# A change to a kernel

A Trainium2 kernel in raw Bass for eight cores. Each change is traced through the code before it is run; then its result is given, and at the end why.

## The inputs

From the reference program:

~~~python
D_MODEL = 2048
BATCH = 8
SEQ = 2048
DEPTH = 1
N_META = 16
D_RNN = D_MODEL
N_RNN_BLOCKS = 8
RNN_BLOCK = D_RNN // N_RNN_BLOCKS
CONV_WIDTH = 4
LRU_C = 8.0
LRU_MIN_RAD = 0.9
LRU_MAX_RAD = 0.999
HEAD_DIM = 64
N_Q_HEADS = D_MODEL // HEAD_DIM
N_KV_HEADS = N_Q_HEADS // 8
GROUP = N_Q_HEADS // N_KV_HEADS
D_ATTN = N_Q_HEADS * HEAD_DIM
D_KV = N_KV_HEADS * HEAD_DIM
WINDOW = 128
BLOCK = 128
ROPE_THETA = 10000.0
NEG_INF = -1e30
N_BRANCHES = 2
LN_EPS = 1e-5
DEEPNORM_ALPHA = (2.0 * DEPTH) ** 0.25
DEEPNORM_BETA = (8.0 * DEPTH) ** -0.25
OFF_GR = D_RNN
OFF_Q = 2 * D_RNN
OFF_K = OFF_Q + D_ATTN
OFF_V = OFF_K + D_KV
OFF_GA = OFF_V + D_KV
OFF_G = OFF_GA + D_ATTN
D_IN = OFF_G + N_BRANCHES * D_MODEL
kernel_name = "hybrid_rglru_swa_sink_gated_merge"
def setup_inputs(seed: int = 0) -> dict:
    key = jax.random.key(seed)
    ks = jax.random.split(key, 24)
    f32 = jnp.float32
    nrm = lambda k, shape, scale: jax.random.normal(k, shape, f32) * scale
    u = jax.random.uniform(ks[12], (DEPTH, D_RNN), f32, LRU_MIN_RAD, LRU_MAX_RAD)
    s_rad = u ** (1.0 / LRU_C)
    lru_lambda = jnp.log(s_rad) - jnp.log1p(-s_rad)
    return {
        "x": jax.random.normal(ks[0], (BATCH, SEQ, D_MODEL), f32),
        "meta_tokens": nrm(ks[1], (N_META, D_MODEL), 1.0),
        "ln_emb_g": 1.0 + nrm(ks[2], (D_MODEL,), 0.01),
        "ln_emb_b": nrm(ks[3], (D_MODEL,), 0.01),
        "w_in": nrm(ks[4], (DEPTH, D_MODEL, D_IN), D_MODEL ** -0.5),
        "b_in": nrm(ks[5], (DEPTH, D_IN), 0.01),
        "conv_w": nrm(ks[6], (DEPTH, CONV_WIDTH, D_RNN), CONV_WIDTH ** -0.5),
        "conv_b": nrm(ks[7], (DEPTH, D_RNN), 0.01),
        "w_ra": nrm(ks[8], (DEPTH, N_RNN_BLOCKS, RNN_BLOCK, RNN_BLOCK), RNN_BLOCK ** -0.5),
        "b_ra": nrm(ks[9], (DEPTH, D_RNN), 0.01),
        "w_ri": nrm(ks[10], (DEPTH, N_RNN_BLOCKS, RNN_BLOCK, RNN_BLOCK), RNN_BLOCK ** -0.5),
        "b_ri": nrm(ks[11], (DEPTH, D_RNN), 0.01),
        "lru_lambda": lru_lambda,
        "sinks": nrm(ks[13], (DEPTH, N_Q_HEADS), 0.5),
        "w_rnn_out": nrm(ks[14], (DEPTH, D_RNN, D_MODEL), D_RNN ** -0.5 * DEEPNORM_BETA),
        "w_attn_out": nrm(ks[15], (DEPTH, D_ATTN, D_MODEL), D_ATTN ** -0.5 * DEEPNORM_BETA),
        "w_o": nrm(ks[16], (DEPTH, D_MODEL, D_MODEL), D_MODEL ** -0.5 * DEEPNORM_BETA),
        "b_o": nrm(ks[17], (DEPTH, D_MODEL), 0.01),
        "ln_g": 1.0 + nrm(ks[18], (DEPTH, D_MODEL), 0.01),
        "ln_b": nrm(ks[19], (DEPTH, D_MODEL), 0.01),
    }
~~~

## The kernel

This version passes the check below. Parts that the changes do not touch are left out, as marked.

~~~python
import contextlib
import numpy as np
import ml_dtypes
import concourse.bass as bass
import concourse.mybir as mybir
from concourse.bass_utils import run_bass_kernel_spmd
F32 = mybir.dt.float32
BF16 = mybir.dt.bfloat16
AF = mybir.ActivationFunctionType
ALU = mybir.AluOpType
D = 2048
SEQ = 2048
NMETA = 16
NT = 1024
OFF_GR, OFF_Q, OFF_K, OFF_V, OFF_GA, OFF_G = 2048, 4096, 6144, 6400, 6656, 8704
D_IN = 12800
LN_EPS = 1e-5
ALPHA = 2.0 ** 0.25
RING = 4
MOVES = 12
KW = 128 + NT
BASE, END = 20608, 229368
TQ, TK, TGA, TGR, TMG = 32, 48, 50, 16, 66
CHUNKS = [((NMETA, 512), (NMETA + 512, 512)), ((0, 512), (512, 512))]
CHUNKS_M = [((0, 348), (348, 346), (694, 346)), ((0, 512), (512, 512))]
OFFS = (NMETA, 0)
class Signal:
    def __init__(self, sem, counts):
        self.sem = sem
        self.counts = counts
        self.n = 0
    def step(self, key, by=1):
        self.n += by
        self.counts[key] = self.n
        return by
    def at(self, key):
        return self.counts[key] if self.counts else 1
class Once:
    def __init__(self, e):
        self.e = e
        self.upto = {}
    def wait_ge(self, signal, key):
        v = signal.at(key)
        if v > self.upto.get(id(signal), 0):
            self.upto[id(signal)] = v
            self.e.wait_ge(signal.sem, v)
class Plan:
    def __init__(self):
        self.steps = []
        self.bank = {}
        self.slot = {}
        self.slot_before = {}
# ... lines 53 to 61 left out
        for ps in range(2):
            self.one(ps)
    def add(self, *step):
        self.steps.append(step)
    def use(self, b):
        self.clock += 1
        self.used[b] = self.clock
    def z(self, key, tile=None):
        b = min(self.zpool, key=lambda i: self.used[i])
        self.use(b)
        self.bank[key] = b
        if tile is not None:
            self.last_group[tile] = key
        self.add("z", key, tile)
    def s(self, key):
        self.sc += 1
        b = 3 + self.sc % 3
        self.use(b)
        self.bank[key] = b
    def w(self, tile, wide=False):
        i = self.wc % RING
        self.wc += 2 if wide else 1
        self.slot[tile] = i
        self.slot_before[tile] = [t for t in self.in_slot[i:i + 1 + wide] if t is not None]
        self.in_slot[i:i + 1 + wide] = [tile] * (1 + wide)
        self.add("w", tile)
    def number(self, what, key):
        n = self.nth.get(what, 0)
        self.nth[what] = n + 1
        self.nth[what, key] = n
    def move(self, key):
        if key[1] == "q":
            self.number("move", key)
        self.add("move", key)
    def rope(self, key, part):
        if part == 0:
            self.number("rope", key)
            early = [k for k in self.ropes if k[0] == key[0]] if key[1] == "k" or key[2] == 0 else None
            self.buf[key] = len(early) % 6 if early is not None else len(self.ropes) % 2
            self.buf_before[key] = ([k for k in self.ropes if self.buf[k] == self.buf[key]] or [None])[-1]
            self.ropes.append(key)
        self.add("rope", key, part)
        if part == 2:
            self.move(key)
    def one(self, ps):
        items = []
        pace = [0.0]
        def item():
            if items:
                items.pop(0)()
        def drain():
            while items:
                item()
        def pump():
            if not items and self.zpool == [0, 1]:
                self.zpool = [0, 1, 2, 6, 7]
            pace[0] += 0.57 if len(items) > 15 else (0.7, 0.72)[ps]
            while pace[0] >= 1.0:
                pace[0] -= 1.0
                item()
        def q_tiles(kh, p):
            for a in range(2):
                self.w((ps, "q", kh, p, a))
        def q_chunk(kh, p, c):
            for a in range(2):
                self.z((ps, "q", kh, p, c, a), (ps, "q", kh, p, a))
                self.rope((ps, "q", kh, p, c), a)
                if a == 1:
                    self.rope((ps, "q", kh, p, c), 2)
                ga_step()
                pump()
        def k_tiles():
            for a in range(2):
                self.w((ps, "k", a))
        def k_group(c, a):
            self.z((ps, "k", c, a), (ps, "k", a))
            self.rope((ps, "k", c), a)
            if a == 1:
                self.rope((ps, "k", c), 2)
        def k_chunk(c):
            for a in range(2):
                k_group(c, a)
        def v_block(b):
            self.z((ps, "v", b), (ps, "v"))
            self.add("v", (ps, "v", b))
        def attend(t):
            self.zpool = [0, 1]
            if t < 32:
                self.add("scores", (ps, t // 8, t % 8))
            if t > 0:
                self.add("weighted", (ps, (t - 1) // 8, (t - 1) % 8))
            if t < 32:
                self.add("mask", (ps, t // 8, t % 8))
            if t > 0:
                self.add("heads", (ps, (t - 1) // 8, (t - 1) % 8))
        waiting = [[], []]
        def ga_step(key=None):
            for k in waiting[1]:
                self.add("silu3", k)
            waiting[1] = waiting[0]
            for k in waiting[0]:
                self.add("silu2", k)
            waiting[0] = []
            if key is not None:
                self.add("silu1", key)
                waiting[0] = [key]
        def ga_tile(j, pieces=[]):
            tile = (ps, "ga", j)
            self.w(tile)
            for c in range(2):
                key = (ps, "ga", j, c)
                self.z(key, tile)
                self.number("ga", key)
                ga_step(key)
                pump()
                for piece in pieces[:2]:
                    conv(*piece)
                del pieces[:2]
        def xr_chunks(ft):
            self.add("halo", (ps, ft))
            tile = (ps, "xr", ft)
            self.w(tile)
            def one(c):
                key = (ps, "xr", ft, c)
                self.z(key, tile)
                self.add("xr", key)
                ga_step()
                pump()
            return [lambda c=c: one(c) for c in range(len(CHUNKS_M[ps]))]
        def xr_tile(ft):
            for f in xr_chunks(ft):
                f()
        def conv(ft, *parts):
            for part in parts or range(5):
                self.add("conv", (ps, ft), part)
# ... lines 197 to 218 left out
        def gr_tile(ft):
            tile = (ps, "gr", ft)
            self.w(tile)
            for c in range(2):
                key = (ps, "gr", ft, c)
                self.z(key, tile)
                self.number("gr", key)
                self.add("gr", key)
        def mg_chunks(which, c):
            tile = (ps, "mg", which, c)
            self.w(tile)
            def one(h):
                self.z((ps, "mg", which, c, h), tile)
                self.add("mg", (ps, "mg", which, c, h))
            return [lambda h=h: one(h) for h in range(2)]
        def y_tile(which, c):
            tile = (ps, "y", which, c)
            self.w(tile)
            for h in range(2):
                key = (ps, "y", which, c, h)
                self.z(key, tile)
                self.add("y", key)
# ... lines 241 to 255 left out
                if 10 <= s <= 17:
                    self.add("emb", s - 10)
                    if s - 8 < 8:
                        self.add("x_again", (ps, "e", s - 8))
            w0 = 20 if ps == 0 else 12
            if w0 <= s < w0 + 8:
                self.add("wo", (ps, (s - w0) // 4, (s - w0) % 4))
        def turn(step):
            if ps == 0 and 13 <= step <= 20:
                self.add("emb_turn", step - 13)
        self.zpool = [0, 1, 2, 6, 7] if ps == 0 else [0, 1, 2, 3, 4, 5, 6, 7]
        if ps == 0:
            self.add("start", 0)
            self.add("stats", 0)
            self.add("root", 0)
            self.add("normal", 0)
            self.add("stats", 1)
            self.add("root", 1)
            self.add("normal", 1)
            self.add("stats", 2)
            for bi in range(9):
                for g in range(3):
                    self.s((ps, "t", bi, g))
                    self.add("turn", (bi, g))
                self.add("leave", (bi, 0))
                if 1 <= bi < 8:
                    self.add("root", bi + 1)
                if bi + 2 < 9:
                    self.add("normal", bi + 2)
                if bi + 3 < 9:
                    self.add("stats", bi + 3)
                self.add("leave", (bi, 1))
                self.add("leave", (bi, 2))
                if bi >= 3:
                    v_block(bi - 3)
                self.s((ps, "t", bi, 3))
                self.add("turn", (bi, 3))
                self.add("leave", (bi, 3))
                if bi == 0:
                    self.add("meta_h", 0)
                if bi == 3:
                    self.z((ps, "vm"), (ps, "v"))
                    self.add("vm", (ps, "vm"))
                if bi == 3:
                    self.add("tables", 0)
                    k_tiles()
                if bi == 6:
                    q_tiles(0, 0)
                if bi >= 7:
                    k_group(0, bi - 7)
            self.zpool = [0, 1, 2, 3, 4, 5, 6, 7]
            v_block(6)
            v_block(7)
            v_block(8)
            k_chunk(1)
            self.add("consts", 0)
            self.add("fixed", 0)
            q_chunk(0, 0, 0)
            k_chunk(2)
            q_chunk(0, 0, 1)
            self.add("values", 0)
            q_tiles(0, 1)
            q_chunk(0, 1, 0)
            q_chunk(0, 1, 1)
            self.add("carry", 0)
        else:
# ... lines 322 to 402 left out
        def out(tb, cg):
            self.z((ps, "o", tb, cg))
            self.add("o", (ps, "o", tb, cg))
# ... lines 406 to 408 left out
        for tb in range(3):
            out(tb, 2)
            out(tb, 3)
            self.add("final", (ps, tb))
            if ps == 0 and tb == 0:
                self.add("h_again", 0)
        for tb in range(3, 8):
# ... lines 416 to 418 left out
def build_program():
    plan = Plan()
    counts = {}
    emit(plan, counts)
    return emit(plan, counts)
def emit(plan, counts):
    nc = bass.Bass("TRN2", target_bir_lowering=False)
    def din(name, shape, dt=F32):
        return nc.dram_tensor(name, list(shape), dt, kind="ExternalInput").ap()
# ... lines 428 to 446 left out
    out_d = nc.dram_tensor("out", [SEQ, D], F32, kind="ExternalOutput").ap()
    r_d = nc.dram_tensor("r_s", [SEQ, D], F32, kind="Internal").ap()
    ht_d = nc.dram_tensor("ht_s", [128, 16, NT], BF16, kind="Internal").ap()
    sbuf = nc.alloc_sbuf_tensor_at("s_all", [128, (END - BASE) // 4], F32, offset=BASE)[:]
    def sb(shape, dt, off):
        n = int(np.prod(shape)) * (2 if dt == BF16 else 4)
        assert BASE <= off and off + n <= END and off % 32 == 0, (off, n)
        w0, cnt = (off - BASE) // 4, int(np.prod(shape))
        v = sbuf[:, w0:w0 + (n + 3) // 4]
# ... lines 456 to 464 left out
    def bump(shape, dt):
        n = int(np.prod(shape)) * (2 if dt == BF16 else 4)
        t = sb(shape, dt, top[0])
        top[0] += (n + 31) // 32 * 32
        return t
    cst = bump([516], F32)
    cstb = bump([704], BF16)
    cln = bump([160], F32)
    identf, ge_c, be_c = cln[:, 0:128], cln[:, 128:144], cln[:, 144:160]
    bin_c, convw, convb = cst[:, 0:100], cst[:, 100:164], cst[:, 164:180]
    hbra, hbri, lam, bv_bc = cst[:, 180:196], cst[:, 196:212], cst[:, 212:228], cst[:, 228:484]
# ... lines 476 to 484 left out
    rs_all = bump([17], F32)
    stats = [bump([4, 6], F32) for i in range(2)]
    sums = [bump([4, 6], F32) for i in range(3)]
    smean = [bump([4], F32) for i in range(2)]
    KTP = bump([4, 128], BF16)
    VtP = bump([2, 4, 64], BF16)
    KM = bump([4, 64], BF16)
    VM = bump([4, 64], BF16)
# ... lines 493 to 502 left out
    FE = F0 + (END - F0) // 32 * 32
    regs = [HT0, OG0]
    HT = [sb([16, NMETA + NT], BF16, HT0), sb([16, NT], BF16, OG0)]
    OG = [sb([16, NT], BF16, OG0), sb([16, NT], BF16, HT0)]
    AT = sb([16, NT], BF16, AT0)
    MX = sb([16, NT], BF16, MX0)
# ... lines 509 to 519 left out
    KT = sb([4, KW], BF16, F0 + 20736)
    Vt = sb([10, 4, 64], BF16, F0 + 29952)
    PT = [[sb([2, 512], BF16, F0 + 35072 + 4096 * i + 2048 * j) for j in range(2)] for i in range(2)]
    lts = [sb([512], F32, F0 + 43264), sb([512], F32, F0 + 18688)]
    KX = sb([4, 8, 192], BF16, AT0)
    MKX = sb([4, 8, 128], BF16, AT0 + 12288)
    VX = [sb([8, 4, 64], BF16, AT0 + 20480 + 4096 * i) for i in range(2)]
    ogt = sb([512], F32, F0 + 16640)
    WX = NMETA + NT
    xr = sb([2, 3 + WX], F32, MX0)
    xc = sb([2, WX], F32, MX0 + 8352)
    xcb = sb([2, WX], BF16, MX0 + 16672)
    s1b = [sb([512], F32, MX0 + 20832 + 2048 * i) for i in range(2)]
    tr = [sb([WX], F32, MX0 + 24928), sb([WX], F32, F0 + 4160)]
    ti = [sb([WX], F32, F0 + 8320 * i) for i in range(2)]
    a2 = sb([2, WX], F32, F0 + 4160 * 3)
    tAB = [sb([NT], F32, FE - 8192), sb([NT], F32, FE - 4096)]
    G2, B2 = sb([D], F32, F0), sb([D], F32, F0 + 8192)
    xj = [sb([D], F32, F0 + 16384 + 8192 * i) for i in range(2)]
    hj = sb([D], BF16, F0 + 32768)
    wo01 = sb([2, 16, 512], BF16, F0)
    wo23 = [sb([2, 16, 512], BF16, regs[i]) for i in range(2)]
    ry = [sb([D], F32, AT0 + 8192 * i) for i in range(3)]
    LG, LB = sb([D], F32, AT0 + 24576), sb([D], F32, FE - 8192)
    psum = nc.alloc_psum_tensor("ps", [128, 4096], F32)[:]
    BK = [psum[:, 512 * i:512 * i + 512] for i in range(8)]
    SM, SX = psum[:, 1024:2048], psum[:, 2048:3072]
    with contextlib.ExitStack() as st:
        def signal(name):
            return Signal(st.enter_context(nc.semaphore(name)), counts.setdefault(name, {}))
        pe_z = signal("pe_dense_done")
        pe_t = signal("pe_turned")
        pe_s = signal("pe_scores_done")
        pe_o = signal("pe_heads_done")
        act_root = signal("act_root")
        act_h = signal("act_h_written")
        act_z = signal("act_dense_read")
        act_p = signal("act_probabilities")
        act_r = signal("act_reciprocal")
        act_silu = signal("act_silu")
        act_gate = signal("act_gate")
        act_decay = signal("act_decay")
        act_const = signal("act_const")
        act_stg = signal("act_stage_full")
        dve_init = signal("dve_init")
        dve_stat = signal("dve_stats")
        dve_norm = signal("dve_normal")
        dve_v = signal("dve_v_written")
        dve_rope = signal("dve_rope")
        dve_mask = signal("dve_masked")
        dve_head = signal("dve_heads_out")
        dve_silu = signal("dve_silu")
        dve_carry = signal("dve_carry")
        dve_conv = signal("dve_conv")
        dve_u = signal("dve_u")
        dve_scan = signal("dve_scan")
        dve_gr = signal("dve_rnn_out")
        dve_y = signal("dve_merged")
        dve_res = signal("dve_residual")
        dve_emb = signal("dve_embedded")
        dve_o = signal("dve_output")
        x_in = [signal(f"x_in{i}") for i in range(4)]
        c_in = {n: signal("in_" + n) for n in ("cln", "sink", "cst", "cstb", "cos0", "sin0", "cos1", "sin1", "wvf", "gain", "bias", "shift")}
        w_in = [signal(f"w_in{i}") for i in range(RING)]
        wg_in = [signal(f"wg_in{i}") for i in range(2)]
# ... lines 585 to 594 left out
        def move_of(key):
            return keys_in[key[0]][key[2]] if key[1] == "k" else moved[plan.nth["move", key] % MOVES]
        def x_block(bi):
            if bi == 0:
                return meta_d, NMETA, 0, 16
            b = bi - 1
            return x_d[b * 128:b * 128 + 128, :], 128, NMETA + b * 128, b
        def wide_v(ps):
            return wv_f if ps == 0 else wv2[plan.slot[1, "v"] // 2]
        def wait_weights(w, tile):
            if tile == (0, "v"):
                w.wait_ge(c_in["wvf"], 0)
            else:
                w.wait_ge(w_in[plan.slot[tile]], tile)
        def k_chunk_of(ps, token):
            return [i for i, (a, n) in enumerate(CHUNKS_M[ps]) if a <= token + OFFS[ps] < a + n][0]
        def move_keys(w, e, key):
            ps = key[0]
            sig, d = move_of(key), ab[plan.buf[key]]
            cs, n = CHUNKS_M[ps][key[2]]
            c1 = 128 + cs - OFFS[ps]
            w.wait_ge(dve_rope, key + (5,))
            if ps == 1:
                w.wait_ge(pe_z, (0, "o", 7, 3))
            for kh in range(4):
                for a in range(2):
                    for half in range(2):
                        r0 = half * 64 + a * 32
                        e.dma_start(out=KT[r0:r0 + 32, kh, c1:c1 + n], in_=d[kh * 32:kh * 32 + 32, a, 0:n]).then_inc(sig.sem, sig.step(key, 16))
        def tensor_program(e):
            w = Once(e)
            freed = {}
            def h_ready(ps, c1, kc):
                if ps == 0:
                    bi = max(0, (c1 - NMETA + 127) // 128)
                    w.wait_ge(act_h, (bi, 3))
                elif kc % 4 == 0:
                    w.wait_ge(h_in[kc // 4], 0)
            def take(b):
                for signal_, key in freed.get(b, ()):
                    w.wait_ge(signal_, key)
            def dense(key, tile):
                ps, kind = key[:2]
                b = plan.bank[key]
                bank = BK[b]
                if kind in ("q", "k", "ga", "xr", "gr", "mg"):
                    c = key[-2] if kind in ("q", "k") else key[-1]
                    cs, n = (CHUNKS_M if kind in ("k", "xr") else CHUNKS)[ps][c]
                    wt = wz[plan.slot[tile]]
                    wait_weights(w, tile)
                    take(b)
                    for kc in range(16):
                        h_ready(ps, cs + n, kc)
                        mm = e.matmul(bank[:, 0:n], lhsT=wt[:, kc, :], rhs=HT[ps][:, kc, cs:cs + n], start=kc == 0, stop=kc == 15)
                    mm.then_inc(pe_z.sem, pe_z.step(key))
                    if kind in ("q", "k"):
                        freed[b] = [(dve_rope, key + ("sin",))]
                    else:
                        freed[b] = [{"ga": (dve_silu, key + (1,)), "gr": (dve_gr, key + (2,))}.get(kind, (act_z, key))]
                elif kind == "y":
                    which, c, h = key[2:]
                    wt, src = wz[plan.slot[tile]], (AT, OG[ps])[which]
                    wait_weights(w, tile)
                    take(b)
                    if which:
                        w.wait_ge(dve_silu, (ps, "ga", 15, 1, 4))
                    else:
                        w.wait_ge(dve_gr, (ps, "gr", 15, 1, 2))
                    for kc in range(16):
                        mm = e.matmul(bank, lhsT=wt[:, kc, :], rhs=src[:, kc, 512 * h:512 * h + 512], start=kc == 0, stop=kc == 15)
                    mm.then_inc(pe_z.sem, pe_z.step(key))
                    freed[b] = [(dve_y, key)]
                elif kind == "v":
                    blk = key[2]
# ... lines 669 to 672 left out
                    take(b)
                    for kc in range(16):
                        h_ready(ps, c1, kc)
                        mm = e.matmul(bank[r0:r0 + t1 - t0, 0:256], lhsT=HT[ps][:, kc, c0:c1], rhs=wide_v(ps)[:, kc, :], start=kc == 0, stop=kc == 15)
                    mm.then_inc(pe_z.sem, pe_z.step(key))
                    freed[b] = [(dve_v, key)]
                elif kind == "vm":
                    wait_weights(w, tile)
                    w.wait_ge(dve_carry, "meta_h")
                    take(b)
                    for kc in range(16):
                        mm = e.matmul(bank[0:80, 0:256], lhsT=hTm[:, kc, :], rhs=wide_v(ps)[:, kc, :], start=kc == 0, stop=kc == 15)
                    mm.then_inc(pe_z.sem, pe_z.step(key))
                    freed[b] = [(dve_v, key)]
                else:
                    tb, cg = key[2:]
                    wo = wo01[:, cg] if cg < 2 else wo23[ps][:, cg - 2]
                    take(b)
                    for kc in range(16):
                        w.wait_ge(dve_y, (ps, "mx", kc, tb // 4))
                        if kc % 4 == 0:
                            w.wait_ge(wo_in[kc // 4], (ps, cg, kc // 4))
                        mm = e.matmul(bank, lhsT=MX[:, kc, tb * 128:tb * 128 + 128], rhs=wo[:, kc, :], start=kc == 0, stop=kc == 15)
                    mm.then_inc(pe_z.sem, pe_z.step(key))
                    freed[b] = [(dve_o, key)]
            for kind, *rest in plan.steps:
                key = rest[0]
                if kind == "z":
                    dense(key, rest[1])
                elif kind == "turn":
                    bi, g = key
                    n = x_block(bi)[1]
                    b = plan.bank[0, "t", bi, g]
                    w.wait_ge(c_in["cln"], 0)
                    w.wait_ge(dve_norm, (bi, 2))
                    take(b)
                    for j in range(4):
                        kc = 4 * g + j
                        mm = e.transpose(out=BK[b][:, j * 128:j * 128 + n], in_=xn[bi % 3][0:n, kc * 128:kc * 128 + 128], identity=identf[0:n, 0:n])
                    mm.then_inc(pe_t.sem, pe_t.step((bi, g)))
                    freed[b] = [(act_h, (bi, g))]
                elif kind == "scores":
                    ps, kh, n = key
                    q, q0 = Qg[kh % 2], n * 128
                    for p in range(2):
                        mk = (ps, "q", kh, p, n // 4)
                        w.wait_ge(move_of(mk), mk)
                    for c in range(len(CHUNKS_M[ps])):
                        w.wait_ge(move_of((ps, "k", c)), (ps, "k", c))
                    w.wait_ge(dve_carry, ("keys", ps))
                    w.wait_ge(act_const, ("meta keys", ps))
                    for half in range(2):
                        r0 = 64 * half
                        take(2 + half)
                        e.matmul(BK[2 + half].rearrange("p (a b) -> p a b", a=4), lhsT=KT[r0:r0 + 64, kh, q0 + 64:q0 + 192], rhs=q[r0:r0 + 64, :, q0:q0 + 128],
                                 start=True, stop=True).then_inc(pe_s.sem, pe_s.step(key + ("m",)))
                        freed[2 + half] = [(act_p, key + (0,))]
                    for j in range(2):
                        for half in range(2):
                            r0 = 64 * half
                            take(4 + half)
                            mm = e.matmul(BK[4 + half].rearrange("p (a b) -> p a b", a=4)[:, :, 64 * j:64 * j + 64],
                                          lhsT=KX[r0:r0 + 64, kh, n, 64 * (1 - j):64 * (1 - j) + 128],
                                          rhs=q[r0:r0 + 64, :, q0 + 64 * j:q0 + 64 * j + 64], start=True, stop=True)
                    mm.then_inc(pe_s.sem, pe_s.step(key + ("x",)))
                    for half in range(2):
                        freed[4 + half] = [(act_p, key + (1,))]
                elif kind == "weighted":
                    ps, kh, n = key
# ... lines 742 to 748 left out
                    for b, den in ((7, 1), (6, 0)):
                        take(b)
                        for half in range(2):
                            e.matmul(BK[b][64 * half:64 * half + 64, :], lhsT=(sum_m0 if alone else sum_m) if den else Vt[:, n + 1, kh, :], rhs=pm[:, half, :],
                                     start=True, stop=False)
                        for j in range(2):
                            for half in range(2):
                                mm = e.matmul(BK[b][64 * half:64 * half + 64, :].rearrange("p (a b) -> p a b", a=4)[:, :, 64 * j:64 * j + 64],
                                              lhsT=(sum_x1 if j else sum_x00 if alone else sum_x0) if den else VX[j][:, n, kh, :],
                                              rhs=px[:, half, :, 64 * j:64 * j + 64], start=False, stop=j == 1)
                        mm.then_inc(pe_o.sem, pe_o.step((ps, kh, n, den)))
                    freed[7] = [(act_r, (ps, kh, n, 0))]
                    freed[6] = [(dve_head, (ps, kh, n, 1))]
                elif kind == "gate":
                    ps, _, ft, gi, c = key
                    nb, f2 = ft // 2, ft % 2
                    cs, n = CHUNKS_M[ps][c]
                    b = plan.bank[key]
                    w.wait_ge(wg_in[nb % 2], (ps, nb))
                    w.wait_ge(dve_conv, (ps, 2 * nb + 1))
                    take(b)
                    for kc in range(2):
                        mm = e.matmul(BK[b][:, 0:n], lhsT=wg[nb % 2][:, gi, kc, f2 * 128:f2 * 128 + 128], rhs=xcb[:, kc, cs:cs + n], start=kc == 0, stop=kc == 1)
                    mm.then_inc(pe_s.sem, pe_s.step(key))
                    freed[b] = [(act_gate, key)]
                elif kind == "emb_turn":
                    w.wait_ge(dve_emb, (key, "h"))
                    for g in range(2):
                        take(6 + g)
                        v = BK[6 + g].bitcast(BF16)
                        for j in range(8):
                            mm = e.transpose(out=v[:, j * 128:j * 128 + 128], in_=hj[:, (8 * g + j) * 128:(8 * g + j + 1) * 128], identity=identb)
                        mm.then_inc(pe_t.sem, pe_t.step(("emb", key, g)))
                        freed[6 + g] = [(act_stg, (key, g))]
        def scalar_program(e):
            w = Once(e)
            loaded = [""]
            def table(name):
                if loaded[0] != name:
                    loaded[0] = name
                    e.preload_act_table_set(name)
            for kind, *rest in plan.steps:
                key = rest[0]
                if kind == "root":
                    n, slot = x_block(key)[1], x_block(key)[3]
                    table("sqrt_and_others")
                    w.wait_ge(dve_init, "eps")
                    w.wait_ge(dve_stat, (key, 4))
                    e.activation(out=rs_all[0:n, slot:slot + 1], in_=mv_all[0:n, slot, 1:2], func=AF.Sqrt, bias=eps_t[0:n, :]).then_inc(act_root.sem, act_root.step(key))
                elif kind == "leave":
                    bi, g = key
                    n, col0 = x_block(bi)[1:3]
                    w.wait_ge(pe_t, (bi, g))
                    for j in range(4):
                        kc = 4 * g + j
                        a = e.activation(out=HT[0][:, kc, col0:col0 + n], in_=BK[plan.bank[0, "t", bi, g]][:, j * 128:j * 128 + n], func=AF.Identity,
                                         scale=ge_c[:, kc:kc + 1], bias=be_c[:, kc:kc + 1])
                    a.then_inc(act_h.sem, act_h.step((bi, g)))
                elif kind == "consts":
                    table("natural_log_exp_and_others")
                    w.wait_ge(c_in["sink"], 0)
                    w.wait_ge(c_in["cst"], 0)
                    e.activation(out=cl[:], in_=lam, func=AF.Exp, scale=-1.0).then_inc(act_const.sem, act_const.step("exp"))
                    w.wait_ge(act_const, "exp")
                    e.activation(out=cl[:], in_=cl[:], func=AF.Ln, bias=one_t[:]).then_inc(act_const.sem, act_const.step("ln"))
                elif kind == "tables" and key == 1:
                    table("natural_log_exp_and_others")
                elif kind == "move" and key[1] == "k" and key not in ((0, "k", 0), (0, "k", 1)):
                    move_keys(w, e, key)
                elif kind == "fixed":
                    if key == 0:
                        w.wait_ge(dve_norm, (8, 2))
                    else:
                        for tb in range(5, 8):
                            w.wait_ge(y_out[tb % 3], (0, tb))
                        w.wait_ge(dve_o, (0, 7, 3))
                    w.wait_ge(c_in["cstb"], 0)
                    e.activation(out=MKX[:].rearrange("p a b c -> p (a b) c"), in_=mask_x.unsqueeze(1).broadcast_to([128, 32, 128]), func=AF.Identity).then_inc(
                        act_const.sem, act_const.step(("masks", key)))
                    w.wait_ge(dve_v, (0, "vm"))
                    vm = VM[:].unsqueeze(1)
# ... lines 830 to 833 left out
                elif kind == "carry":
                    w.wait_ge(dve_carry, "meta keys")
                    e.activation(out=KX[:, :, :, 64:128], in_=KM[:].unsqueeze(2).broadcast_to([128, 4, 8, 64]), func=AF.Identity).then_inc(
                        act_const.sem, act_const.step(("meta keys", key)))
                    w.wait_ge(c_in["sink"], 0)
                    w.wait_ge(act_const, ("masks", key))
                    for j in range(2):
# ... lines 841 to 854 left out
                elif kind == "weighted":
# ... lines 856 to 858 left out
                    if n >= 2 or kh > 0:
                        w.wait_ge(dve_head, (ps, kh, n - 2, 1) if n >= 2 else (ps, kh - 1, n + 6, 1))
                    e.activation(out=lt, in_=BK[7], func=AF.Ln).then_inc(act_r.sem, act_r.step((ps, kh, n, 0)))
                    w.wait_ge(act_r, (ps, kh, n, 0))
                    e.activation(out=lt, in_=lt, func=AF.Exp, scale=-1.0).then_inc(act_r.sem, act_r.step((ps, kh, n, 1)))
# ... lines 864 to 871 left out
                elif kind == "xr":
# ... lines 873 to 877 left out
                    else:
                        w.wait_ge(pe_s, (ps, 2, 7, "x"))
                    e.activation(out=xr[:, ft % 2, 3 + cs:3 + cs + n], in_=BK[plan.bank[key]][:, 0:n], func=AF.Identity, bias=bin_c[:, ft:ft + 1]).then_inc(
                        act_z.sem, act_z.step(key))
                elif kind == "gate":
# ... lines 883 to 894 left out
                    if ft >= 2:
                        w.wait_ge(dve_scan, (ps, ft - 2, 1)) if gi == 0 else w.wait_ge(dve_gr, (ps, "gr", ft - 2, 1, 1))
                    e.activation(out=((tr, ti)[gi][f2])[:, cs:cs + n], in_=BK[plan.bank[key]][:, 0:n], func=AF.Tanh, scale=0.5,
                                 bias=(hbra, hbri)[gi][:, ft:ft + 1]).then_inc(act_gate.sem, act_gate.step(key))
                elif kind == "decay":
# ... lines 900 to 915 left out
                elif kind == "roots":
                    ps, nb = key
                    W = OFFS[ps] + NT
# ... lines 919 to 922 left out
                elif kind == "gr":
# ... lines 924 to 927 left out
                    if i >= 2:
                        w.wait_ge(dve_gr, i - 2)
                    e.activation(out=s1b[i % 2], in_=BK[plan.bank[key]], func=AF.Tanh, scale=0.5, bias=hbin_c[:, TGR + ft:TGR + ft + 1]).then_inc(
                        act_z.sem, act_z.step(key))
                elif kind == "mg":
# ... lines 933 to 938 left out
                    else:
                        w.wait_ge(dve_head, (ps, 3, 7, 1))
                    e.activation(out=tAB[which][:, 512 * h:512 * h + 512], in_=BK[plan.bank[key]], func=AF.Tanh, scale=0.5, bias=hbin_c[:, t:t + 1]).then_inc(
                        act_z.sem, act_z.step(key))
                elif kind == "emb_turn":
                    if key > 0:
                        w.wait_ge(h_out, key - 1)
                    for g in range(2):
                        w.wait_ge(pe_t, ("emb", key, g))
                        e.activation(out=stg[:, 8 * g:8 * g + 8, :], in_=BK[6 + g].bitcast(BF16).rearrange("p (a b) -> p a b", a=8), func=AF.Identity).then_inc(
                            act_stg.sem, act_stg.step((key, g)))
                elif kind == "emb":
# ... lines 951 to 965 left out
        def vector_program(e):
            w = Once(e)
            def block_stats(x, n, st_, mv, sig, key):
                for j in range(4):
                    e.bn_stats(out=st_[0:n, j, :], in_=x[0:n, j * 512:(j + 1) * 512]).then_inc(sig.sem, sig.step((key, j)))
                w.wait_ge(sig, (key, 3))
                e.bn_aggr(out=mv, in_=st_[0:n].rearrange("p a b -> p (a b)")).then_inc(sig.sem, sig.step((key, 4)))
            def v4(a):
                return a.rearrange("p (a b) -> p a b", a=4)
            def normalise(ps, tb, h, nh):
                m, c0, c1 = smean[tb % 2], D * h // nh, D * (h + 1) // nh
                v = ry[tb % 3][:, c0:c1]
                w.wait_ge(dve_o, (ps, tb, "rstd"))
                e.scalar_tensor_tensor(out=v, in0=v, scalar=m[:, 0:1], in1=LG[:, c0:c1], op0=ALU.subtract, op1=ALU.mult).then_inc(
                    dve_o.sem, dve_o.step((ps, tb, h, "c")))
                w.wait_ge(dve_o, (ps, tb, h, "c"))
                e.scalar_tensor_tensor(out=v, in0=v, scalar=m[:, 3:4], in1=LB[:, c0:c1], op0=ALU.mult, op1=ALU.add).then_inc(
                    dve_o.sem, dve_o.step((ps, tb, h)))
            for kind, *rest in plan.steps:
                key = rest[0]
                if kind == "start":
                    e.memset(eps_t[:], LN_EPS)
                    e.memset(one_t[:], 1.0).then_inc(dve_init.sem, dve_init.step("eps"))
                    for t in (halo, hlast, VM, KM, hTm):
                        e.memset(t[:], 0.0).then_inc(dve_init.sem, dve_init.step("init"))
                elif kind == "stats":
                    _, n, _, slot = x_block(key)
                    w.wait_ge(x_in[key % 4], key)
                    if key >= 2:
                        w.wait_ge(dve_stat, (key - 2, 4))
                    block_stats(xb[key % 4], n, stats[key % 2], mv_all[0:n, slot, :], dve_stat, key)
                elif kind == "normal":
                    _, n, _, slot = x_block(key)
                    r = rs_all[0:n, slot:slot + 1]
                    w.wait_ge(act_root, key)
                    e.reciprocal(out=r, in_=r).then_inc(dve_norm.sem, dve_norm.step((key, 1)))
                    if key >= 3:
                        w.wait_ge(pe_t, (key - 3, 3))
                    w.wait_ge(dve_stat, (key, 4))
                    w.wait_ge(dve_norm, (key, 1))
                    e.tensor_scalar(out=xn[key % 3][0:n, :], in0=xb[key % 4][0:n, :], scalar1=mv_all[0:n, slot, 0:1], scalar2=r,
                                    op0=ALU.subtract, op1=ALU.mult).then_inc(dve_norm.sem, dve_norm.step((key, 2)))
                elif kind == "meta_h":
                    w.wait_ge(act_h, (0, 3))
                    w.wait_ge(dve_init, "init")
                    e.tensor_copy(out=hTm[:, :, 0:16], in_=HT[0][:, :, 0:16])
                    e.tensor_copy(out=hTm[:, :, 64:80], in_=HT[0][:, :, 0:16]).then_inc(dve_carry.sem, dve_carry.step("meta_h"))
                elif kind == "v":
                    ps, _, b = key
                    w.wait_ge(pe_z, key)
                    w.wait_ge(c_in["cst"], 0)
                    r0, r1 = 64 if b == 0 else 0, 64 if b == 8 else 128
                    e.tensor_tensor(out=Vt[r0:r1, b + 1, :, :], in0=v4(BK[plan.bank[key]][r0:r1, 0:256]), in1=v4(bv_bc[r0:r1]), op=ALU.add).then_inc(dve_v.sem, dve_v.step(key))
                elif kind == "vm":
                    w.wait_ge(pe_z, key)
                    w.wait_ge(c_in["cst"], 0)
                    w.wait_ge(dve_init, "init")
                    for half in range(2):
                        r0 = half * 64
                        e.tensor_tensor(out=VM[r0:r0 + 16, :, :], in0=v4(BK[plan.bank[key]][r0:r0 + 16, 0:256]), in1=v4(bv_bc[r0:r0 + 16]),
                                        op=ALU.add).then_inc(dve_v.sem, dve_v.step(key))
                elif kind == "rope":
                    ps, c, part = key[0], key[-1], rest[1]
                    cs, n = (CHUNKS_M if key[1] == "k" else CHUNKS)[ps][c]
                    t = TK if key[1] == "k" else TQ + 4 * key[2] + 2 * key[3]
                    i = plan.nth["rope", key]
                    t1, t2, t3, t4 = [r[:, 0:n] for r in rt]
                    cos, sin = cosT[:, cs:cs + n], sinT[:, cs:cs + n]
                    if part < 2:
                        z, bias = BK[plan.bank[key + (part,)]][:, 0:n], bin_c[:, t + part:t + part + 1]
                        if part == 0:
                            w.wait_ge(c_in["cst"], 0)
                            w.wait_ge(c_in["cos" + str(ps)], 0)
                            w.wait_ge(c_in["sin" + str(ps)], 0)
                            if i >= 1:
                                w.wait_ge(dve_rope, i - 1)
# ... lines 1042 to 1107 left out
                elif kind == "heads":
# ... lines 1109 to 1113 left out
                    if kh in (0, 3):
                        e.tensor_tensor(out=dst, in0=v4(BK[6]), in1=v4(lt), op=ALU.mult).then_inc(dve_head.sem, dve_head.step(key + (1,)))
                    else:
                        if n > 0 or kh > 1:
                            w.wait_ge(dve_head, (ps, kh, n - 1, 2) if n > 0 else (ps, kh - 1, 7, 2))
                        e.tensor_tensor(out=ogt, in0=BK[6], in1=lt, op=ALU.mult).then_inc(dve_head.sem, dve_head.step(key + (1,)))
                        w.wait_ge(dve_head, key + (1,))
                        w.wait_ge(dve_silu, (ps, "ga", 4 * kh + 3, n // 4, 3))
                        e.tensor_tensor(out=dst, in0=v4(ogt), in1=dst, op=ALU.mult).then_inc(dve_head.sem, dve_head.step(key + (2,)))
                elif kind == "silu1":
# ... lines 1124 to 1126 left out
                    if nth >= 2:
                        w.wait_ge(dve_silu, nth - 2)
                    e.tensor_scalar(out=gz[i], in0=BK[plan.bank[key]], scalar1=bin_c[:, TGA + j:TGA + j + 1], scalar2=-80.0, op0=ALU.add, op1=ALU.max).then_inc(
                        dve_silu.sem, dve_silu.step(key + (1,)))
                elif kind == "silu3":
# ... lines 1132 to 1203 left out
                elif kind == "gr":
                    ps, _, ft, c = key
                    cs, n = CHUNKS[ps][c]
                    i = plan.nth["gr", key]
                    s, zb = s1b[i % 2], BK[plan.bank[key]]
                    w.wait_ge(act_z, key)
                    w.wait_ge(dve_scan, (ps, ft, 1))
# ... lines 1211 to 1219 left out
                elif kind == "y":
# ... lines 1221 to 1223 left out
                    w.wait_ge(pe_z, key)
                    e.scalar_tensor_tensor(out=d, in0=d, scalar=1.0, in1=BK[plan.bank[key]], op0=ALU.add, op1=ALU.mult).then_inc(dve_y.sem, dve_y.step(key))
                    if which == 0:
                        w.wait_ge(dve_y, key)
# ... lines 1228 to 1234 left out
                elif kind == "res_consts":
                    w.wait_ge(c_in["gain"], ("r", key))
                    e.tensor_scalar(out=G2[:], in0=G2[:], scalar1=ALPHA, scalar2=None, op0=ALU.mult).then_inc(dve_res.sem, dve_res.step((key, "g")))
                    w.wait_ge(c_in["bias"], ("r", key))
                    w.wait_ge(c_in["shift"], key)
                    e.scalar_tensor_tensor(out=B2[:], in0=B2[:], scalar=ALPHA, in1=xj[0][:], op0=ALU.mult, op1=ALU.add).then_inc(dve_res.sem, dve_res.step((key, "b")))
                elif kind == "res":
# ... lines 1242 to 1248 left out
                elif kind == "emb":
# ... lines 1250 to 1253 left out
                    if key >= 2:
                        w.wait_ge(dve_emb, (key - 2, 4))
                    block_stats(x, 128, stats[key % 2], mv_all[:, slot, :], dve_emb, key)
                    w.wait_ge(act_root, ("emb", key))
                    e.reciprocal(out=rs, in_=rs).then_inc(dve_emb.sem, dve_emb.step((key, "r")))
                    w.wait_ge(dve_emb, (key, "r"))
                    w.wait_ge(c_in["gain"], ("e", 0))
                    e.scalar_tensor_tensor(out=x[:], in0=x[:], scalar=mv_all[:, slot, 0:1], in1=G2[:], op0=ALU.subtract, op1=ALU.mult).then_inc(dve_emb.sem, dve_emb.step((key, "c")))
                    w.wait_ge(dve_emb, (key, "c"))
                    w.wait_ge(c_in["bias"], ("e", 0))
                    if key > 0:
                        w.wait_ge(pe_t, ("emb", key - 1, 1))
                    e.scalar_tensor_tensor(out=hj[:], in0=x[:], scalar=rs, in1=B2[:], op0=ALU.mult, op1=ALU.add).then_inc(dve_emb.sem, dve_emb.step((key, "h")))
                elif kind == "o":
# ... lines 1268 to 1272 left out
                    w.wait_ge(pe_z, key)
                    e.scalar_tensor_tensor(out=y, in0=BK[plan.bank[key]], scalar=0.5, in1=y, op0=ALU.mult, op1=ALU.add).then_inc(dve_o.sem, dve_o.step(key))
                    w.wait_ge(dve_o, key)
                    e.bn_stats(out=sums[tb % 3][:, cg, :], in_=y).then_inc(dve_o.sem, dve_o.step((ps, tb, cg, "s")))
                elif kind == "final":
# ... lines 1278 to 1284 left out
                    e.reciprocal(out=m[:, 3:4], in_=m[:, 3:4]).then_inc(dve_o.sem, dve_o.step((ps, tb, "rstd")))
                    w.wait_ge(c_in["gain"], ("o", ps))
                    w.wait_ge(c_in["bias"], ("o", ps))
                    if (ps, tb) != (0, 7):
                        nh = 4 if (ps, tb) == (1, 7) else 1
# ... lines 1290 to 1293 left out
        def gpsimd_program(e):
            w = Once(e)
            for kind, *rest in plan.steps:
                key = rest[0]
                if kind == "start":
                    w.wait_ge(x_in[1], 1)
                    e.dma_start(out=wv_f[:], in_=w_v_d).then_inc(c_in["wvf"].sem, c_in["wvf"].step(0, 16))
                    w.wait_ge(x_in[6 % 4], 6)
                elif kind == "w":
# ... lines 1303 to 1309 left out
                    else:
# ... lines 1311 to 1313 left out
                        e.dma_start(out=wz[i][:], in_=src).then_inc(w_in[i].sem, w_in[i].step(key, 16))
                elif kind == "tables" and key == 1:
                    w.wait_ge(pe_z, (0, "o", 7, 3))
                    e.dma_start(out=cosT[:, 0:NT], in_=cos_d[:, NMETA + NT:NMETA + 2 * NT]).then_inc(c_in["cos1"].sem, c_in["cos1"].step(0, 16))
                    e.dma_start(out=sinT[:, 0:NT], in_=sin_d[:, NMETA + NT:NMETA + 2 * NT]).then_inc(c_in["sin1"].sem, c_in["sin1"].step(0, 16))
                elif kind == "wg":
                    ps, nb = key
# ... lines 1321 to 1342 left out
        def sync_program(e):
            w = Once(e)
            def load_x(bi):
                src, n = x_block(bi)[:2]
                e.dma_start(out=xb[bi % 4][0:n, :], in_=src).then_inc(x_in[bi % 4].sem, x_in[bi % 4].step(bi, 16))
            def load(name, key, dst, src):
                e.dma_start(out=dst, in_=src).then_inc(c_in[name].sem, c_in[name].step(key, 16))
            for kind, *rest in plan.steps:
                key = rest[0]
                if kind == "start":
                    load_x(0)
                    load("cln", 0, cln, cln_d)
                    load_x(1)
                    for j in range(2):
# ... lines 1357 to 1437 left out
                elif kind == "h_again":
                    w.wait_ge(h_out, 7)
                    w.wait_ge(pe_z, (0, "y", 1, 15, 1))
                    for q in range(4):
                        e.dma_start(out=HT[1][:, 4 * q:4 * q + 4, :], in_=ht_d[:, 4 * q:4 * q + 4, :]).then_inc(h_in[q].sem, h_in[q].step(0, 16))
                elif kind == "stored" or kind == "final" and key != (0, 7):
                    ps, tb = key
# ... lines 1445 to 1466 left out
        def _(e):
            tensor_program(e)
        @block.scalar
        def _(e):
            scalar_program(e)
        @block.vector
        def _(e):
            vector_program(e)
        @block.gpsimd
        def _(e):
            gpsimd_program(e)
        @block.sync
        def _(e):
            sync_program(e)
    return nc
def _host_layout(inp):
# ... lines 1483 to 1530 left out
    common = {
# ... lines 1532 to 1545 left out
        "cos_t": np.ascontiguousarray(np.tile(np.cos(ang).astype(f), (4, 1))),
        "sin_t": np.ascontiguousarray(np.tile(np.sin(ang).astype(f), (4, 1))),
# ... lines 1548 to 1556 left out
def kernel(**inputs):
    nc = build_program()
    maps = _host_layout(inputs)
    res = run_bass_kernel_spmd(nc, maps, core_ids=list(range(8)))
    out = np.stack([np.asarray(r["out"], dtype=np.float32) for r in res.results], axis=0)
    return out
~~~

## The check

Each version is built for the chip and then run in the instruction-level simulator with its race detector on. The run must end, and the outputs must be finite and agree with the reference within bounds. A version can fail by a data race, a semaphore race, a deadlock, NaN or inf, wrong values, a read of memory that it has not written, or a refusal by the build. The simulator fills memory that was never written with NaN and refuses most reads of bytes that still belong to an earlier tile. The race detector takes semaphore waits and drains, with what follows from them, as order. Queue order serves between TensorE's matmuls and transposes, except in the row-tile case below; on another engine it does not order a compute instruction's write after an earlier compute instruction's read, whatever the distance. It also counts as data races, when nothing orders them, two engines on one PSUM bank and 32-partition quadrant, reads included; two matmuls from different row tiles of one tiling mode into one bank and quadrant; and two Pool instructions in which different Q7 cores both read or both write the same 16 partitions, the cores being counted from each operand's start partition. A wait on an engine's compute instruction covers its earlier compute instructions. Most reads of SBUF or PSUM bytes last written under another tensor's name are refused, padding included.

## Change 1, to the kernel above

~~~diff
--- before.py
+++ after.py
@@ -280,10 +280,6 @@
                 self.add("leave", (bi, 0))
                 if 1 <= bi < 8:
                     self.add("root", bi + 1)
-                if bi + 2 < 9:
-                    self.add("normal", bi + 2)
-                if bi + 3 < 9:
-                    self.add("stats", bi + 3)
                 self.add("leave", (bi, 1))
                 self.add("leave", (bi, 2))
                 if bi >= 3:
@@ -291,6 +287,10 @@
                 self.s((ps, "t", bi, 3))
                 self.add("turn", (bi, 3))
                 self.add("leave", (bi, 3))
+                if bi + 2 < 9:
+                    self.add("normal", bi + 2)
+                if bi + 3 < 9:
+                    self.add("stats", bi + 3)
                 if bi == 0:
                     self.add("meta_h", 0)
                 if bi == 3:
@@ -553,6 +553,7 @@
         pe_o = signal("pe_heads_done")
         act_root = signal("act_root")
         act_h = signal("act_h_written")
+        dve_h = signal("dve_h_written")
         act_z = signal("act_dense_read")
         act_p = signal("act_probabilities")
         act_r = signal("act_reciprocal")
@@ -628,6 +629,7 @@
                 if ps == 0:
                     bi = max(0, (c1 - NMETA + 127) // 128)
                     w.wait_ge(act_h, (bi, 3))
+                    w.wait_ge(dve_h, bi)
                 elif kc % 4 == 0:
                     w.wait_ge(h_in[kc // 4], 0)
             def take(b):
@@ -710,7 +712,7 @@
                         kc = 4 * g + j
                         mm = e.transpose(out=BK[b][:, j * 128:j * 128 + n], in_=xn[bi % 3][0:n, kc * 128:kc * 128 + 128], identity=identf[0:n, 0:n])
                     mm.then_inc(pe_t.sem, pe_t.step((bi, g)))
-                    freed[b] = [(act_h, (bi, g))]
+                    freed[b] = [(act_h, (bi, g))] + ([(dve_h, bi)] if g == 3 else [])
                 elif kind == "scores":
                     ps, kh, n = key
                     q, q0 = Qg[kh % 2], n * 128
@@ -799,7 +801,7 @@
                     bi, g = key
                     n, col0 = x_block(bi)[1:3]
                     w.wait_ge(pe_t, (bi, g))
-                    for j in range(4):
+                    for j in range(2 if g == 3 else 4):
                         kc = 4 * g + j
                         a = e.activation(out=HT[0][:, kc, col0:col0 + n], in_=BK[plan.bank[0, "t", bi, g]][:, j * 128:j * 128 + n], func=AF.Identity,
                                          scale=ge_c[:, kc:kc + 1], bias=be_c[:, kc:kc + 1])
@@ -1005,8 +1007,19 @@
                     w.wait_ge(dve_norm, (key, 1))
                     e.tensor_scalar(out=xn[key % 3][0:n, :], in0=xb[key % 4][0:n, :], scalar1=mv_all[0:n, slot, 0:1], scalar2=r,
                                     op0=ALU.subtract, op1=ALU.mult).then_inc(dve_norm.sem, dve_norm.step((key, 2)))
+                elif kind == "leave" and key[1] == 3:
+                    bi, g = key
+                    n, col0 = x_block(bi)[1:3]
+                    w.wait_ge(c_in["cln"], 0)
+                    w.wait_ge(act_h, (bi, g))
+                    for j in (2, 3):
+                        kc = 4 * g + j
+                        a = e.tensor_scalar(out=HT[0][:, kc, col0:col0 + n], in0=BK[plan.bank[0, "t", bi, g]][:, j * 128:j * 128 + n], scalar1=ge_c[:, kc:kc + 1],
+                                            scalar2=be_c[:, kc:kc + 1], op0=ALU.mult, op1=ALU.add)
+                    a.then_inc(dve_h.sem, dve_h.step(bi))
                 elif kind == "meta_h":
                     w.wait_ge(act_h, (0, 3))
+                    w.wait_ge(dve_h, 0)
                     w.wait_ge(dve_init, "init")
                     e.tensor_copy(out=hTm[:, :, 0:16], in_=HT[0][:, :, 0:16])
                     e.tensor_copy(out=hTm[:, :, 64:80], in_=HT[0][:, :, 0:16]).then_inc(dve_carry.sem, dve_carry.step("meta_h"))
~~~

### Trace

1. The hunks, in order.
 - Plan: "normal" bi+2 and "stats" bi+3 move from after "leave" (bi,0) to after "leave" (bi,3), ahead of "meta_h" and "vm".
 - New semaphore `dve_h`.
 - `h_ready` for pass 0 gains `w.wait_ge(dve_h, bi)`.
 - "turn": `freed[b]` also lists `(dve_h, bi)` when g is 3.
 - ScalarE "leave": with g 3 only j = 0, 1 run (kc 12, 13).
 - VectorE gains "leave" for g 3: j = 2, 3 (kc 14, 15), PSUM to `HT[0]`.
 - "meta_h" also waits on `dve_h` 0.

2. Are all columns of `HT[0]` still written? For g = 0, 1, 2 ScalarE writes kc 0..11. For g = 3 it writes 12 and 13, and VectorE writes 14 and 15, with the same `col0:col0 + n`. Block 0 has n 16 at column 0, block 1 has 128 at 16, block 8 ends at 1040. Coverage is whole and the halves are disjoint bytes.

3. Is the new instruction legal? `in0` is fp32 PSUM over 128 partitions, the scalars are `ge_c` and `be_c`, both fp32 [128,1] in SBUF, and the output is bf16 SBUF. There is one PSUM tensor input, and the Trainium skill's VectorE page asks only that two pointer scalars share a dtype. The output is in SBUF, so the narrow PSUM write rule does not apply. mult then add gives scale*x + bias, the value that Identity gave. The transpose wrote `BK[b][:, j*128:j*128+n]`, exactly what is read.

4. Could ScalarE and VectorE read one bank at once? In block 0 the banks cycle through three, call them p, q, r: (0,0) p, (0,1) q, (0,2) r, (0,3) p. VectorE waits `w.wait_ge(act_h, (bi, g))`, whose increment sits on the j = 1 activation, the last ScalarE read of p there. ScalarE then moves to (1,0) in q, (1,1) in r, (1,2) in p. That last read needs `pe_t` (1,2), and the turn for (1,2) calls `take(p)`, which waits for `act_h` (0,3) and `dve_h` 0. So TensorE's write and ScalarE's later read both follow VectorE's read. `dve_h` increments on the j = 3 instruction, and a wait on it covers j = 2.

5. A middle trip: (4,3) has position 19, bank 19 % 3 = 1 in the cycle; the next user is position 22, (5,2), which takes `dve_h` 4. At the end, (8,3) leaves both entries in `freed` for its bank. When `zpool` widens to all eight banks, `dense` calls `take(b)` before its matmuls and waits for both. While the loop runs `zpool` is [0, 1, 2, 6, 7], apart from `3 + self.sc % 3`. Nothing is open here.

6. Does every reader of `HT[0]` wait for kc 14 and 15? `dense` calls `h_ready` for each kc in the projections and in "v". For k chunk 0, c1 is 348, and (332 + 127) // 128 = 3. For 694 it is 805 // 128 = 6, for 1040 it is 1151 // 128 = 8. `dve_h` counts bi + 1, in order on one engine, so the wait for 8 means 9, and all earlier blocks are in. "vm" reads `hTm` instead, through `dve_carry`. "meta_h" reads all sixteen kc of block 0 and now waits for `dve_h` 0 explicitly. That matters since the skill's VectorE page says that its drain does not make a same-engine read after write safe.

7. Are `ge_c` and `be_c` there? VectorE waits `c_in["cln"]`, one load, key 0. ScalarE gets the same through the turn's wait.

8. Could the bytes of `HT[0]` still be in use by something earlier, or be overwritten early later? VectorE's wait on `act_h` (bi,3) carries every order that ScalarE had before its own write. Later users of that region, such as `wo23[0]` and `OG[1]`, follow TensorE's reads, and those reads waited on `dve_h`. Their exact waits are left out in part (sync_program, gpsimd_program), but anything that follows the projections follows the VectorE writes too.

9. Does the new order deadlock? VectorE, trip 0: leave (0,3), normal 2, stats 3, meta_h. Leave (0,3) needs `act_h` (0,3), which needs the four turns of block 0 and so only normal 0. Normal 2 waits `act_root` 2, which ScalarE issues in trip 1 after leave (1,0). That needs turn (1,0): norm 1 from before the loop and bank q, freed by `act_h` (0,1). Root 2 needs stats 2, also from before the loop. So normal 2 proceeds.

10. Trip 1: VectorE leave (1,3) needs ScalarE's leaves of block 1 and root 2. Turn (1,2) needs `dve_h` 0, signalled before normal 2 in VectorE's order. Then normal 3 waits root 3, in trip 2 after leave (2,0); turn (2,0) needs norm 2, already issued. Root 3 needs stats 3 from trip 0. It also waits `pe_t` (0,3), past.

11. Trip 3: VectorE runs v 0, leave (3,3), normal 5, stats 6, vm. Is v 0 now ahead of something that it needs? Its matmuls stand after turn (3,2), which needs norm 3 (trip 1) and `dve_h` 2 (trip 2). With block 0's end at 64 tokens, as `r0 = 64` suggests, `h_ready` asks for block 1; the lines setting c1 are left out. Normal 5 waits root 5, in trip 4 after leave (4,0). Turn (4,0) follows vm's matmuls, which need `meta_h` (trip 0), the weights and a bank. The bank is not held by an unissued VectorE step, since only v 0 has used the pool. So normal 5 is released.

12. v 0 also waits `c_in["cst"]`, and formerly came after normal 5. The load of `cst` is in left-out sync lines. x loads have four slots, so block 8 needs normal 4, issued in trip 2; nothing printed ties that load to normal 5.

13. Trip 7 has no normal: v 4, leave (7,3), rope on k. v 4 reuses the bank of v 0, k that of vm; both are done in trip 3. Trip 8: v 5, leave (8,3), rope. Root 8, in trip 7, needs stats 8, issued in trip 5. Normal 8 was in trip 6 and waits root 8 after leave (7,0), whose turn needs norm 7 from trip 5. The chain ends cleanly.

14. Does the two-pass counting hold? In the first pass TensorE is emitted while `dve_h` counts are empty, so `at` gives 1. On VectorE, `step(0)` comes before meta_h's `at(0)`. The second pass finds keys 0..8, and `h_ready` asks for no other. Only VectorE increments `dve_h`, so no semaphore race appears. One more semaphore leaves the visible total under the 256 on the core, of which some are reserved.

15. `xn` and `stats` reuse: normal keeps `pe_t` (key-3, 3) and stats keeps `dve_stat` (key-2, 4). The refill of `xb` is left out, and the order of normal steps among themselves is unchanged.

16. Weighed up: no fault is found. The riskiest new access is VectorE's read of a bank shared with ScalarE; `w.wait_ge(act_h, (bi, g))` closes one side and the added `freed[b]` entry the other. What remains is the left-out sync order around `cst`. The forecast is that the version passes.

Verdict before the run: it passes the check (chance of passing: 90 in 100).

### Result

The version passed the check.

## Why change 1 passed

A near version failed with a data race:

~~~text
PsumBankConflict: PSUM bank conflict (core 0): DVE READ(ps) and the earlier Activation READ(ps) both use PSUM bank 4, partitions 0-31, and nothing orders them: the earlier instruction is Activation instruction #16 and engine DVE is only synchronized with Activation instructions through #6.
Prior Instruction I-13278 : ACT Activation out=[dt.bfloat16@s_all_43_set+28256:[[104380, 128], [1, 16]]] in=[dt.float32@ps_set+2176:[[4096, 128], [1, 16]], dt.float32@s_all_43_set+1029:[[52190, 128], [1, 1]], dt.float32@s_all_43_set+1013:[[52190, 128], [1, 1]], 0] func=ActivationFunctionType.Identity  update:S[act_h_written]++1
[cut]
~~~

From that version to this one:

~~~diff
--- before.py
+++ after.py
@@ -1012,5 +1012,5 @@
                     n, col0 = x_block(bi)[1:3]
                     w.wait_ge(c_in["cln"], 0)
-                    w.wait_ge(pe_t, (bi, g))
+                    w.wait_ge(act_h, (bi, g))
                     for j in (2, 3):
                         kc = 4 * g + j
~~~

The place most easily broken is one PSUM bank read by two engines. In the kernel above only ScalarE emptied a turned bank, and TensorE's `take(b)` on `act_h` kept the engines apart. Now g = 3 is split: ScalarE reads j = 0 and 1, VectorE j = 2 and 3, over the same partitions.

The deciding rule, which the message applies to two reads, is that two engines on one bank and quadrant conflict, read against read; the Trainium skill's PSUM page includes disjoint columns.

`w.wait_ge(act_h, (bi, g))` keeps it right: that increment is on the j = 1 activation. The near version had `w.wait_ge(pe_t, (bi, g))`. Through it VectorE knew only what TensorE had waited for: `act_h` (0,0), since (0,3) reuses that bank. By count, two roots and four activations make #6. The message's #16 reads `ps_set+2176`, which is bank 4 plus 128 with 16 columns, so j = 1 of block 0's (0,3). The line with the DVE instruction is cut; in `vector_program` the reads directly behind the changed wait are j = 2 and 3 of the same bank.

The other side is closed by `[(dve_h, bi)] if g == 3`: (1,2) takes that bank next and waits for VectorE. Readers of kc 14 and 15 wait for `dve_h` in `h_ready` and "meta_h".

The trace in hindsight. The forecast was right. Step 4 decided it: it named the bank shared by the two readers, the `act_h` wait and the `freed` entry, and the near run confirms the first. Recounted: (4,3) is position 19 and its bank's next user is 22, (5,2); for the three k chunks `h_ready` asks for blocks 3, 6 and 8; root 2, root 5 and root 8 stand in trips 1, 4 and 7.

Step 8 rested on left-out waits for later users of the region, step 11 on the unseen c1, step 12 on the unseen `cst` load, and step 15 on the unseen refill of `xb`. The pass settles these for the simulator; a chip was not run.

To carry over. When the emptying of one PSUM bank and quadrant is split between ScalarE and VectorE, check that the second reader is ordered after the first reader's last instruction there and not merely after the matmul, and that the next writer there is ordered after both.
